# Rework of the FFN down-projection schedule: weight-split order in pass 1, gain products and closing norm work in pass 2, and the block order entering the second FFN

A Trainium2 kernel in Tile, reviewed for correctness before it was run.

## The reference

~~~python
import math
import jax, jax.numpy as jnp
from jax import lax
import numpy as np
D_MODEL = 1024
BATCH = 1
SEQ = 512
DEPTH = 2
N_A = DEPTH // 2
N_B = DEPTH - N_A
POOL_WINDOWS = (2, 4, 8, 16)
N_POOL_GROUPS = len(POOL_WINDOWS)
GROUP_CH = D_MODEL // N_POOL_GROUPS
HEAD_DIM = 64
N_Q_HEADS = D_MODEL // HEAD_DIM
N_KV_HEADS = 4
Q_PER_KV = N_Q_HEADS // N_KV_HEADS
WINDOW = 128
BLOCK = 128
ROPE_THETA = 10000.0
ATTN_SCALE = 1.0 / math.sqrt(HEAD_DIM)
NEG_INF = -1e30
D_FF = 2816
CONV_WIDTH = 3
RMS_EPS = 1e-6
kernel_name = "yoco_pool_swa_sink_hybrid"
def rms_norm(x, g):
    xf = x.astype(jnp.float32)
    y = xf * lax.rsqrt(jnp.mean(xf * xf, axis=-1, keepdims=True) + RMS_EPS)
    return (y * g.astype(jnp.float32)).astype(x.dtype)
def pool_mixer(h, w_pool, scale):
    B, S, D = h.shape
    hf = h.astype(jnp.float32)
    csum = jnp.concatenate([jnp.zeros((B, 1, D), jnp.float32), jnp.cumsum(hf, axis=1)], axis=1)
    t = jnp.arange(1, S + 1)
    diffs = []
    for gi, w in enumerate(POOL_WINDOWS):
        sl = slice(gi * GROUP_CH, (gi + 1) * GROUP_CH)
        lo = jnp.maximum(t - w, 0)
        cnt = jnp.minimum(t, w).astype(jnp.float32)
        mean = (csum[:, 1:, sl] - csum[:, lo, sl]) / cnt[None, :, None]
        diffs.append(mean - hf[..., sl])
    d = jnp.stack(diffs, axis=2).astype(h.dtype)
    y = jnp.einsum('bsgc,gcd->bsgd', d, w_pool).reshape(B, S, D)
    return y * scale
def conv_glu_ffn(h, w_in, conv_w, conv_b, w_out):
    S = h.shape[1]
    u = h @ w_in
    up = jnp.pad(u, ((0, 0), (CONV_WIDTH - 1, 0), (0, 0)))
    u = sum(conv_w[k] * up[:, k:k + S] for k in range(CONV_WIDTH)) + conv_b
    gate, val = jnp.split(u, 2, axis=-1)
    return (jax.nn.gelu(gate, approximate=True) * val) @ w_out
def rope(x, cos, sin):
    xf = x.astype(jnp.float32)
    x1, x2 = jnp.split(xf, 2, axis=-1)
    return jnp.concatenate([x1 * cos - x2 * sin, x2 * cos + x1 * sin], axis=-1).astype(x.dtype)
def rope_tables(positions):
    inv_freq = 1.0 / (ROPE_THETA ** (jnp.arange(0, HEAD_DIM, 2, dtype=jnp.float32) / HEAD_DIM))
    ang = positions.astype(jnp.float32)[..., None] * inv_freq
    return jnp.cos(ang)[:, :, None, :], jnp.sin(ang)[:, :, None, :]
def band_blocks(t):
    B, S = t.shape[:2]
    nb = S // BLOCK
    tb = t.reshape(B, nb, BLOCK, N_KV_HEADS, HEAD_DIM)
    prev = jnp.pad(tb, ((0, 0), (1, 0), (0, 0), (0, 0), (0, 0)))[:, :-1]
    return jnp.concatenate([prev, tb], axis=2).astype(jnp.float32)
def swa_sink_attention(q, kk, vv, sinks):
    B, S = q.shape[:2]
    nb = S // BLOCK
    qb = q.reshape(B, nb, BLOCK, N_KV_HEADS, Q_PER_KV, HEAD_DIM).astype(jnp.float32) * ATTN_SCALE
    s = jnp.einsum('bnqhgd,bnkhd->bnhgqk', qb, kk)
    qi = jnp.arange(BLOCK)[:, None]
    kj = jnp.arange(2 * BLOCK)[None, :]
    rel = BLOCK + qi - kj
    blk = jnp.arange(nb)[:, None, None]
    valid = (rel >= 0) & (rel < WINDOW) & (blk * BLOCK + kj - BLOCK >= 0)
    s = jnp.where(valid[None, :, None, None], s, NEG_INF)
    sink = sinks.astype(jnp.float32).reshape(N_KV_HEADS, Q_PER_KV)[None, None, :, :, None, None]
    m = jnp.maximum(jnp.max(s, axis=-1, keepdims=True), sink)
    p = jnp.exp(s - m)
    denom = jnp.sum(p, axis=-1) + jnp.exp(sink - m)[..., 0]
    o = jnp.einsum('bnhgqk,bnkhd->bnhgqd', p, vv) / denom[..., None]
    o = o.transpose(0, 1, 4, 2, 3, 5).reshape(B, S, N_Q_HEADS * HEAD_DIM)
    return o.astype(q.dtype)
def setup_inputs(seed: int = 0) -> dict:
    key = jax.random.key(seed)
    ks = jax.random.split(key, 20)
    f32 = jnp.float32
    D, F = D_MODEL, D_FF
    HQD, HKVD = N_Q_HEADS * HEAD_DIM, N_KV_HEADS * HEAD_DIM
    def gain(k, shape):
        return 1.0 + 0.05 * jax.random.normal(k, shape, f32)
    x = jax.random.normal(ks[0], (BATCH, SEQ, D), f32)
    positions = jnp.broadcast_to(jnp.arange(SEQ, dtype=jnp.int32)[None, :], (BATCH, SEQ))
    return {
        "x": x,
        "positions": positions,
        "mix_pre_g": gain(ks[1], (DEPTH, D)),
        "mix_post_g": gain(ks[2], (DEPTH, D)),
        "pool_w": jax.random.normal(ks[3], (N_A, N_POOL_GROUPS, GROUP_CH, GROUP_CH), f32) * GROUP_CH ** -0.5,
        "pool_scale": 1.0 + 0.1 * jax.random.normal(ks[4], (N_A, D), f32),
        "kv_norm_g": gain(ks[5], (D,)),
        "w_kv": jax.random.normal(ks[6], (D, 2 * HKVD), f32) * D ** -0.5,
        "w_q": jax.random.normal(ks[7], (N_B, D, HQD), f32) * D ** -0.5,
        "w_o": jax.random.normal(ks[8], (N_B, HQD, D), f32) * HQD ** -0.5,
        "sinks": jax.random.normal(ks[9], (N_B, N_Q_HEADS), f32),
        "ffn_pre_g": gain(ks[10], (DEPTH, D)),
        "ffn_post_g": gain(ks[11], (DEPTH, D)),
        "ffn_w_in": jax.random.normal(ks[12], (DEPTH, D, 2 * F), f32) * D ** -0.5,
        "ffn_conv_w": jax.random.normal(ks[13], (DEPTH, CONV_WIDTH, 2 * F), f32) * CONV_WIDTH ** -0.5,
        "ffn_conv_b": 0.01 * jax.random.normal(ks[14], (DEPTH, 2 * F), f32),
        "ffn_w_out": jax.random.normal(ks[15], (DEPTH, F, D), f32) * F ** -0.5,
    }
def reference(x, positions, mix_pre_g, mix_post_g, pool_w, pool_scale, kv_norm_g, w_kv,
              w_q, w_o, sinks, ffn_pre_g, ffn_post_g, ffn_w_in, ffn_conv_w, ffn_conv_b, ffn_w_out):
    B, S, D = x.shape
    cos, sin = rope_tables(positions)
    kk = vv = None
    for layer in range(DEPTH):
        h = rms_norm(x, mix_pre_g[layer])
        if layer < N_A:
            m = pool_mixer(h, pool_w[layer], pool_scale[layer])
        else:
            if layer == N_A:
                hkv = rms_norm(x, kv_norm_g)
                kv = (hkv @ w_kv).reshape(B, S, 2, N_KV_HEADS, HEAD_DIM)
                k_shared = rope(kv[:, :, 0], cos, sin)
                kk, vv = band_blocks(k_shared), band_blocks(kv[:, :, 1])
            j = layer - N_A
            q = rope((h @ w_q[j]).reshape(B, S, N_Q_HEADS, HEAD_DIM), cos, sin)
            m = swa_sink_attention(q, kk, vv, sinks[j]) @ w_o[j]
        x = x + rms_norm(m, mix_post_g[layer])
        f = conv_glu_ffn(rms_norm(x, ffn_pre_g[layer]), ffn_w_in[layer], ffn_conv_w[layer],
                         ffn_conv_b[layer], ffn_w_out[layer])
        x = x + rms_norm(f, ffn_post_g[layer])
    return x
_drawn_inputs = setup_inputs
def setup_inputs(seed=0):
    import zlib
    import numpy as np
    out = dict(_drawn_inputs(seed))
    spreads = {}
    factors = {'sinks': 2.681, 'ffn_conv_b': 3.54}
    for name, (base, spread) in spreads.items():
        noise = np.random.default_rng([zlib.crc32(name.encode()), seed]).standard_normal(out[name].shape)
        drawn = base * np.exp(spread * noise) if base else spread * noise
        out[name] = __import__('jax').numpy.asarray(drawn.astype(out[name].dtype))
    for name, factor in factors.items():
        out[name] = (out[name] * factor).astype(out[name].dtype)
    return out
~~~

## The kernel before

This version passed the check below.

Parts that the change does not touch are left out, as marked.

~~~python
import math
from contextlib import ExitStack
import numpy as np
import concourse.bass as bass
import concourse.tile as tile
from concourse import mybir
F32 = mybir.dt.float32
F32R = mybir.dt.float32r
I32 = mybir.dt.int32
AF = mybir.ActivationFunctionType
ALU = mybir.AluOpType
PSUM = bass.MemoryType.PSUM
P = 128
S = 512
D = 1024
NB = S // P
KC = D // P
FF = 2816
NF = FF // P
NH = 16
NKV = 4
HD = 64
WINDOWS = (2, 4, 8, 16)
EPS = 1e-6
SCALE = 1.0 / math.sqrt(HD)
NEG = -1e30
THETA = 10000.0
NP = NF // 2
U_POOL = 0
U_IN = (1, 53)
U_D1 = (23, 75)
U_D2 = (34, 86)
U_D3 = (37, 89)
U_K, U_V, U_Q, U_O = 43, 44, 45, 49
N_UNITS = 95
READY = (U_K, U_V, U_Q, U_Q + 1, U_IN[1], U_IN[1] + 1)
N_SLOTS = 3
W_OUT = (23, 66)
W_SHIFT = -9
C_ID = 0
C_GAIN = 128
C_LATE = C_GAIN + 24
C_MASK = C_LATE
C_FREQ = C_MASK + 256
C_CONV = C_FREQ + 32
C_END = C_CONV + 2 * 44 * 4
EDGE = max(WINDOWS)
TWO_PI = 2.0 * math.pi
MAGIC = 12582912.0
# ... lines 50 to 58 left out
def build(nc, tc, ctx, a, out):
    ctx_mix = ExitStack()
    pw = ctx.enter_context(tc.tile_pool(name="pw", bufs=N_SLOTS))
    pc = ctx.enter_context(tc.tile_pool(name="pc", bufs=1))
    ps = ctx.enter_context(tc.tile_pool(name="ps", bufs=8, space=PSUM))
    pd = ctx.enter_context(tc.tile_pool(name="pd", bufs=1, space=bass.MemoryType.DRAM))
    def bank(name):
        return ps.tile([P, 512], F32, tag="ps", name=name)
    warm = pc.tile([P, P], F32, tag="t4", name="warm", bufs=3)
    nc.vector.memset(warm, 1.0)
    row = pc.tile([P, D], F32, tag="bc", name="row", bufs=2)
    nc.vector.memset(row, 0.0)
    nc.sync.dma_start(row[0:1], a["pool_scale"])
    x = [pc.tile([P, D], F32, tag="x", name=f"x{b}", bufs=4) for b in range(NB)]
    def new_xT(name):
        h = pc.tile([P, NB, KC, P], F32R, tag="xTh", name=f"xTh_{name}")
        l = pc.tile([P, NB, KC, P], F32R, tag="xTl", name=f"xTl_{name}")
# ... lines 76 to 79 left out
    cst = pc.tile([P, C_FREQ], F32, tag="cst", name="cst")
# ... lines 81 to 87 left out
    def load_conv(l):
        convs[l] = pc.tile([P, 44 * 4], F32, tag="conv", name=f"conv{l}")
# ... lines 90 to 94 left out
    mhalf = pc.tile([P, 1], F32, tag="mhalf", name="mhalf")
    nc.gpsimd.memset(mhalf, -0.5)
    raws, slots, homes = {}, {}, {}
    def dram(name, n, dt=F32):
        return pd.tile([P, n], dt, tag=name, name=name)
# ... lines 100 to 102 left out
    def source(i):
        for l in range(2):
            if U_D1[l] <= i < U_D2[l]:
                p = i - U_D1[l]
                return 2048, [(0, a["ws"][W_OUT[l] + p][:, 0:512]), (512, sums[l][p][:, :])]
            if U_D2[l] <= i < U_D3[l]:
# ... lines 109 to 111 left out
            if U_D3[l] <= i < U_D3[l] + 6:
                m = i - U_D3[l]
                q = range(2 * m, min(2 * m + 2, NP))
                return len(q) * 1024, [((p % 2) * 1024, a["ws"][W_OUT[l] + p][:, 1024:2048]) for p in q]
        return 2048, [(0, a["ws"][i if i < U_D1[0] else i + W_SHIFT])]
    def load(i):
        if i in raws or i in ready or i >= N_UNITS:
            return
        r = pw.tile([P, 2048], F32, tag="raw", name=f"raw{i}", bufs=2)
# ... lines 121 to 123 left out
    def new_slot(i):
        pool, t = homes.get(i, (pw, ""))
        return tuple(pool.tile([P, 2048], F32R, tag=n + t, name=f"{n}{i}") for n in ("wh", "wl"))
    def prepare(i, h):
        r = pc.tile([P, 1024], F32, tag="t4", name=f"r{i}_{h}", bufs=3)
        hi = pc.tile([P, 1024], F32R, tag="t4", name=f"h{i}_{h}", bufs=3)
# ... lines 130 to 134 left out
        for k in range(4 if i < U_IN[1] else 0):
            c = slice(k * 256, (k + 1) * 256)
            g = gain_col(1 if i >= U_Q else 2, h * 4 + k)
            nc.scalar.activation(hi[:, c], r[:, c], AF.Identity, scale=g)
            nc.vector.scalar_tensor_tensor(r[:, c].bitcast(F32R), r[:, c], g, hi[:, c].bitcast(F32), ALU.mult, ALU.subtract)
        nc.sync.dma_start(ready[i][0][:, s], hi.bitcast(F32))
        nc.sync.dma_start(ready[i][1][:, s], r)
    def scale(i, q):
        load(i)
        o = C_GAIN + (1 if i >= U_Q else 2) * KC + 2 * q
        r3 = raws[i][:, q * 512 : (q + 1) * 512].rearrange("p (k c) -> p k c", k=2)
        nc.gpsimd.tensor_tensor(r3, r3, cst[:, o : o + 2].unsqueeze(2).to_broadcast([P, 2, 256]), ALU.mult)
    deferred = []
    def piece(i, q, low=None, defer=False):
# ... lines 149 to 163 left out
    def split(i):
# ... lines 165 to 189 left out
        for k in (1, 2):
            load(i + k)
    def ahead(i, n=N_SLOTS):
        for k in range(i, i + n):
            split(k)
    def bcast_row(ap, name):
        t = pc.tile([P, D], F32, tag="bc", name=name, bufs=2)
        nc.sync.dma_start(t, ap.partition_broadcast(P))
        return t
    def square(junk, src, ss, h, first):
        nc.scalar.activation(junk, src, AF.Square, scale=1.0 / math.sqrt(D), accum_out=ss[:, h : h + 1])
        if first:
            nc.gpsimd.tensor_scalar(ss[:, h : h + 1], ss[:, h : h + 1], EPS, None, ALU.add)
    def new_ss(name):
        return pc.tile([P, 4], F32, tag="ss", name=f"ss_{name}", bufs=6)
    def rstd_end(ss):
        nc.gpsimd.tensor_tensor(ss[:, 2:3], ss[:, 0:1], ss[:, 1:2], ALU.add)
        nc.gpsimd.tensor_tensor(ss[:, 3:4], ss[:, 2:3], mhalf, ALU.pow)
        return ss[:, 3:4]
# ... lines 209 to 215 left out
    def post_norm(b, acc, grow, name, pool=None):
        if pool is None:
            ts_ = halves(pc.tile([P, D], F32, tag="t4", name=f"pt_{name}{b}", bufs=3))
        else:
            ts_ = [pool.tile([P, 512], F32, tag="qT", name=f"pt_{name}{b}_{h}", bufs=2) for h in range(2)]
        r = rstd_of(acc, ts_, f"p_{name}{b}")
        gs, xs = halves(grow), halves(x[b])
        for h in range(2):
            nc.vector.tensor_tensor(ts_[h], acc[h], gs[h], ALU.mult)
        for h in range(2):
            nc.vector.scalar_tensor_tensor(xs[h], ts_[h], r, xs[h], ALU.mult, ALU.add)
    xna, xnr = {}, {}
    def pre_a(b):
        xna[b] = pc.tile([P, D], F32, tag="t4", name=f"xn_a{b}", bufs=3)
        xnr[b] = rstd_of(halves(x[b]), halves(xna[b]), f"n_a{b}")
    def pre_b(b):
        for h in range(2):
            o, i = halves(xna[b])[h], halves(x[b])[h]
            if b < 2:
                nc.scalar.activation(o, i, AF.Identity, scale=xnr[b])
            else:
                nc.vector.tensor_scalar(o, i, xnr[b], None, ALU.mult)
    def pre_norm(b, grow, name):
        xn = pc.tile([P, D], F32, tag="t4", name=f"xn_{name}{b}", bufs=3)
        r = rstd_of(halves(x[b]), halves(xn), f"n_{name}{b}")
        for h in range(2):
            o, i = halves(xn)[h], halves(x[b])[h]
            nc.vector.scalar_tensor_tensor(o, i, r, halves(grow)[h], ALU.mult, ALU.mult)
        return xn
    def transpose_in(b, xn, xT, name):
# ... lines 246 to 258 left out
    pm = ctx_mix.enter_context(tc.tile_pool(name="mix", bufs=1, reuse_waits="tile"))
    band = pm.tile([P, 4, 2 * P + EDGE], F32, tag="band", name="band")
# ... lines 261 to 267 left out
    load(U_IN[0])
    pre_row = bcast_row(a["ffn_pre_g"][0], "fpre0")
    load(U_IN[0] + 1)
    nc.sync.dma_start(cst[:, C_LATE:C_FREQ], a["cst"][:, C_LATE:C_FREQ])
# ... lines 272 to 278 left out
    wp = pm.tile([P, 8, 256], F32, tag="wp", name="wp")
    xns, xnf = {}, {}
    def mix_norm(b):
        xm = pm.tile([P, D], F32, tag="xm", name=f"xm{b}", bufs=NB)
        r = rstd_of(halves(x[b]), halves(xm), f"m{b}")
        for h in range(2):
            nc.vector.tensor_scalar(halves(xm)[h], halves(x[b])[h], r, None, ALU.mult)
        xns[b] = xm
    parts = [pm.tile([P, D], F32R, tag=f"row{i}", name=f"row{i}") for i in range(2)]
    one = pm.tile([P, P], F32R, tag="one", name="one")
# ... lines 289 to 292 left out
    def mix_weights():
# ... lines 294 to 297 left out
        for c in range(8):
            g = c // 2
            nc.vector.scalar_tensor_tensor(wp[:, c, :], pr[:, c * 256 : (c + 1) * 256], gain_col(0, c),
                                           scale_row[g // 2][:, (g % 2) * 256 : (g % 2 + 1) * 256], ALU.mult, ALU.mult)
    def mix_pool(b):
        d = pm.tile([P, D], F32, tag="d", name=f"d{b}", bufs=2)
# ... lines 304 to 327 left out
    def mix_pre(b):
        xnf[b] = pre_norm(b, pre_row, "f0")
    def mix_T(b):
        transpose_in(b, xnf[b], xT, "f0")
    def low(i, q):
        piece(i, q, nc.gpsimd)
# ... lines 334 to 366 left out
    def start0():
        yield 0, (0, 2)
        mix_T(2)
        yield 1, (0, 2), (0,)
        mix_T(3)
        ctx_mix.close()
        yield 1, (0, 2), (1,)
        ahead(U_IN[0])
        rope_tables()
        yield 0, (2, 4)
        yield 1, (2, 4)
    sin_t = pc.tile([P, NB, 32], F32, tag="sin", name="sin_t")
    cos_t = pc.tile([P, NB, 32], F32, tag="cos", name="cos_t")
    def rope_tables():
        small = pc.tile([P, 32 + 2 * NB], F32, tag="t4", name="freq", bufs=3)
# ... lines 382 to 384 left out
        rp = pc.tile([P, 4, NB, 32], F32, tag="t4", name="rope_tmp", bufs=3)
        ang, n, nh, r = (rp[:, i] for i in range(4))
        nc.sync.dma_start(freq, a["cst"][:, C_FREQ:C_CONV])
        for b in range(NB):
            nc.vector.tensor_scalar(ang[:, b, :], freq, posf[:, b : b + 1], None, ALU.mult)
        nc.vector.tensor_scalar(n, ang, 1.0 / TWO_PI, MAGIC, ALU.mult, ALU.add)
        nc.vector.tensor_scalar(n, n, MAGIC, None, ALU.subtract)
        nc.vector.tensor_scalar(nh, n, 2.0 ** -11, MAGIC, ALU.mult, ALU.add)
        nc.vector.tensor_scalar(nh, nh, MAGIC, 2.0 ** 11, ALU.subtract, ALU.mult)
        nc.vector.tensor_tensor(n, n, nh, ALU.subtract)
        pieces = _pieces(TWO_PI, 11, 4)
        src = ang
        for c in pieces:
            nc.vector.scalar_tensor_tensor(r, nh, -c, src, ALU.mult, ALU.add)
            src = r
        for c in pieces:
            nc.vector.scalar_tensor_tensor(r, n, -c, r, ALU.mult, ALU.add)
        pi_f = 3.1415925
        nc.vector.tensor_scalar(r, r, pi_f, -pi_f, ALU.min, ALU.max)
        nc.scalar.activation(sin_t, r, AF.Sin)
        nc.vector.scalar_tensor_tensor(ang, r, -1.0, r, ALU.mult, ALU.max)
        nc.vector.tensor_scalar(ang, ang, -1.0, math.pi / 2, ALU.mult, ALU.add)
        nc.scalar.activation(cos_t, ang, AF.Sin)
    def up(l, xT, j, accs, blks, sides=(0, 1)):
# ... lines 409 to 424 left out
    def ffn(l, xT, accs, post_row):
        with tc.tile_pool(name=f"ffn{l}", bufs=1, reuse_waits="tile") as pf:
            G2 = pf.tile([P, NP, 3, 256], F32, tag="G2", name=f"G2_{l}")
            with tc.tile_pool(name=f"ffn{l}a", bufs=1, reuse_waits="tile") as p1:
                first(l, xT, accs, p1, G2)
                X = pass1(l)
            with tc.tile_pool(name=f"ffn{l}b", bufs=1, reuse_waits="tile") as p2:
                pass2(l, p2, G2, X, post_row)
    g_parts, G1s = {}, {}
    def first(l, xT, accs, p1, G2):
        G1 = G1s[l] = p1.tile([P, NP * 768 + 256], F32, tag="G1", name=f"G1_{l}")
        def w4(name, dt=F32):
            return p1.tile([P, 1024], dt, tag="w4", name=name, bufs=5)
        def conv(t, u, ch):
            nc.scalar.activation(t, u, AF.Identity, bias=conv_col(l, ch, 3), scale=conv_col(l, ch, 2))
            nc.vector.scalar_tensor_tensor(t[:, 1:], u[:, : S - 1], conv_col(l, ch, 1), t[:, 1:], ALU.mult, ALU.add)
            nc.vector.scalar_tensor_tensor(t[:, 2:], u[:, : S - 2], conv_col(l, ch, 0), t[:, 2:], ALU.mult, ALU.add)
        def act(j):
            p, odd = divmod(j, 2)
# ... lines 444 to 450 left out
                g, tg, tv = G2[:, p, 0:3:2, :], *(v.rearrange("p (h t) -> p h t", h=2) for v in (tg, tv))
            else:
                g = G1[:, o : o + 512]
            nc.vector.tensor_tensor(g, tg, tv, ALU.mult)
        def g_sums(p):
            o = p * 768
            s2, a11, s1 = (G1[:, o + k * 256 : o + (k + 1) * 256] for k in (1, 2, 3))
            nc.gpsimd.tensor_tensor(s1, s1, G2[:, p, 2, :], ALU.add)
            nc.gpsimd.tensor_tensor(s2, s1, a11, ALU.subtract)
            nc.gpsimd.tensor_tensor(G2[:, p, 1, :], G2[:, p, 0, :], s2, ALU.subtract)
        def w_sums(p):
            q = [w4(f"q{l}_{p}_{i}") for i in range(2)]
            for i in range(2):
                nc.sync.dma_start(q[i], a["ws"][W_OUT[l] + p][:, i * 1024 : (i + 1) * 1024])
            (b11, b12), (b21, b22) = halves(q[0]), halves(q[1])
            nc.gpsimd.tensor_tensor(b22, b22, b12, ALU.subtract)
            nc.gpsimd.tensor_tensor(b12, b12, b11, ALU.subtract)
            nc.gpsimd.tensor_tensor(b11, b11, b22, ALU.add)
            nc.gpsimd.tensor_tensor(b21, b21, b11, ALU.subtract)
            nc.sync.dma_start(sums[l][p][:, 0:1024], q[0])
            nc.sync.dma_start(sums[l][p][:, 1024:1536], b22)
            nc.sync.dma_start(sums4[l][p // 4][:, (p % 4) * 512 : (p % 4 + 1) * 512], b21)
        def split1(p):
            o = p * 768
            nc.vector.tensor_tensor(G1[:, o : o + 256], G2[:, p, 2, :], G1[:, o + 256 : o + 512], ALU.subtract)
            h, lo = w4(f"gh_{l}_{p}", F32R), w4(f"gl_{l}_{p}", F32R)
            nc.scalar.copy(h, G1[:, o : o + 1024])
            nc.vector.tensor_tensor(lo, G1[:, o : o + 1024], h.bitcast(F32), ALU.subtract)
            g_parts[l, 1, p] = (h, lo)
        g_parts[l, 1] = split1
        for j in range(NF):
            if j >= len(accs):
                up(l, xT, j, accs, (0, NB))
            if j % 2 == 0:
                w_sums(j // 2)
            if j >= NF - 2:
                split1(j - (NF - 2))
            act(j)
            if l == 0 and j >= 3 and j % 3 != 2 and j < 21:
                k = (j - 3) // 3 * 2 + j % 3
                prepare(READY[k // 2], k % 2)
            if j % 2:
                g_sums(j // 2)
            ahead(U_IN[l] + j)
    def product(unit, w, g, go, acc, is_, start, stop):
        hi, lo = slots[unit]
        ws = slice(w, w + 512)
        for i in is_:
            gs = slice(go + i * P, go + (i + 1) * P)
            mm3(acc[i], g[0][:, gs], g[1][:, gs], hi[:, ws], lo[:, ws], start, stop)
    def pass1(l):
        split1 = g_parts[l, 1]
        X = {q: [bank(f"dn{l}_{q}_{i}") for i in range(2)] for q in (1, 6, 5, 7)}
        of = {1: (0, 512), 6: (512, 256), 5: (1024, 768), 7: (1536, 0)}
        NT = 2
        def make(q, p):
            w, go = of[q]
            product(U_D1[l] + p, w, g_parts[l, 1, p], go, X[q], (0, 1), p == 0, p == NP - 1)
        for p in range(NP - NT):
            split1(p + 2)
            for q in of:
                make(q, p)
            ahead(U_D1[l] + p)
        for q in of:
            for p in range(NP - NT, NP):
                make(q, p)
        return X
    def pass2(l, p2, G2, X, post_row):
        Z12 = pc.tile([P, D], F32, tag="bc", name=f"Z12_{l}", bufs=2)
        Z11 = pc.tile([P, D], F32, tag="t4", name=f"Z11_{l}", bufs=3)
        Z2 = pc.tile([P, 4 * D], F32, tag="xTh", name=f"Z2_{l}")
        gx = pc.tile([P, 4 * D], F32R, tag="xTl", name=f"gx_{l}")
        Z = {"11": halves(Z11), "12": halves(Z12), "21": halves(Z2[:, 0:D]), "22": halves(Z2[:, D : 2 * D])}
        gains = halves(post_row)
        G = {}
        def split2(n, m):
            k = min(4 if n == 2 else 2, NP - (4 if n == 2 else 2) * m)
            if n == 2 and m < 2:
                h, lo = (gx[:, (2 * m + c) * 1024 : (2 * m + c + 1) * 1024] for c in range(2))
            else:
                h, lo = (p2.tile([P, 1024], F32R, tag="g", name=f"{c}{n}_{l}_{m}", bufs=8) for c in ("gh", "gl"))
            if n == 2:
                g = G2[:, 4 * m : 4 * m + k, 2, :]
                o = [t[:, : k * 256].rearrange("p (k t) -> p k t", t=256) for t in (h, lo)]
            else:
                g = G2[:, 2 * m : 2 * m + k, 0:2, :].rearrange("p k q t -> p k (q t)")
                o = [t[:, : k * 512].rearrange("p (k t) -> p k t", t=512) for t in (h, lo)]
            nc.scalar.copy(o[0], g)
            nc.vector.tensor_tensor(o[1], g, o[0].bitcast(F32), ALU.subtract)
            G[n, m] = (h, lo)
        homes[U_D2[l] + 1] = homes[U_D3[l] + 2] = homes[U_D3[l] + 5] = (p2, "x")
        for t in ("whx", "wlx"):
            p2.tile([P, 2048], F32R, tag=t, name=f"first_{t}{l}")
        todo = [(2, 0), (2, 1), (2, 2), *((3, m) for m in range(6))]
        def soon(k):
            if k < len(todo):
                n, m = todo[k]
                split((U_D2 if n == 2 else U_D3)[l] + m)
                split2(n, m)
        def add(z, i, q):
            nc.vector.tensor_tensor(Z[z][i], Z[z][i], X[q][i], ALU.add)
        soon(0)
        for i in range(2):
            nc.scalar.copy(Z["11"][i], X[1][i])
            nc.vector.tensor_tensor(Z["21"][i], Z["11"][i], X[6][i], ALU.add)
        soon(1)
        for i in range(2):
            nc.vector.tensor_tensor(Z["12"][i], Z["21"][i], X[5][i], ALU.add)
        for q in (4, 2, 3):
            X[q] = [bank(f"dn{l}_{q}_{i}") for i in range(2)]
        ss, rs = {}, {}
        def square_of(z, i, q):
            b = i + (2 if z[0] == "2" else 0)
            first = b not in ss
            if first:
                ss[b] = new_ss(f"p_f{l}{b}")
            square(X[q][i], Z[z][i], ss[b], int(z[1]) - 1, first)
        def gain(z, i):
            nc.vector.tensor_tensor(Z[z][i], Z[z][i], gains[int(z[1]) - 1], ALU.mult)
        def root(b):
            rs[b] = rstd_end(ss[b])
        def update(b):
            r = rs[b]
            for h in range(2):
                xs = halves(x[b])[h]
                nc.vector.scalar_tensor_tensor(xs, Z[f"{b // 2 + 1}{h + 1}"][b % 2], r, xs, ALU.mult, ALU.add)
                if l == 1:
                    nc.sync.dma_start(out[b][:, h * 512 : (h + 1) * 512], xs)
        def then(f, b):
            if l == 0:
                f(b)
        for m in range(3):
            for p in range(4 * m, min(4 * m + 4, NP)):
                product(U_D2[l] + m, (p % 4) * 512, G[2, m], (p % 4) * 256, X[4], (0, 1), p == 0, p == NP - 1)
            soon(m + 2)
            if m < 2:
                nc.vector.tensor_tensor(Z["22"][m], Z["12"][m], X[7][m], ALU.add)
                add("21", m, 7)
                square_of("22", m, 7)
            else:
                for i in range(2):
                    gain("22", i)
        of = {3: (512, 256), 2: (0, 0)}
        def make(q, p, is_):
            w, go = of[q]
            o = p % 2
            product(U_D3[l] + p // 2, o * 1024 + w, G[3, p // 2], o * 512 + go, X[q], is_, p == 0, p == NP - 1)
        NT = 3
        for p in range(NP - NT):
            for q in of:
                make(q, p, (0, 1))
            if p == 0:
                for i in range(2):
                    add("21", i, 4)
                    square_of("21", i, 4)
                    root(2 + i)
                soon(5)
                for i in range(2):
                    gain("21", i)
                soon(6)
                for i in range(2):
                    update(2 + i)
            if p == 2:
                then(pre_a, 2)
                then(pre_b, 2)
                soon(7)
                then(pre_a, 3)
                then(pre_b, 3)
            if p == 5:
                soon(8)
                then(split, U_K)
            if p == 7:
                then(split, U_V)
                then(to_attention, 2)
        for i in range(2):
            for q in of:
                for p in range(NP - NT, NP):
                    make(q, p, (i,))
                if i == 0 and q == 3:
                    then(to_attention, 3)
        add("12", 0, 3)
        square_of("12", 0, 3)
        add("11", 0, 2)
        square_of("11", 0, 2)
        root(0)
        gain("12", 0)
        gain("11", 0)
        add("12", 1, 3)
        square_of("12", 1, 3)
        update(0)
        add("11", 1, 2)
        square_of("11", 1, 2)
        root(1)
        gain("12", 1)
        gain("11", 1)
        then(pre_a, 0)
        update(1)
        then(pre_b, 0)
        then(pre_a, 1)
        then(pre_b, 1)
    accs = ffn_start(0, xT, start0())
    post_row = bcast_row(a["ffn_post_g"][0], "fpost0")
    nxt = {}
    def to_attention(b):
        if "xT" not in nxt:
            nxt["xT"] = new_xT("a")
        transpose_in(b, xna[b], nxt["xT"], "a")
    ffn(0, xT, accs, post_row)
    load_conv(1)
    xTa = nxt["xT"]
    with tc.tile_pool(name="att", bufs=1, reuse_waits="tile") as pa:
        kT = [pa.tile([P, NKV, S], F32R, tag=f"kT{i}", name=f"kT{i}") for i in range(2)]
        V = [pa.tile([P, NB, 256], F32R, tag=f"V{i}", name=f"V{i}") for i in range(2)]
        sink = pa.tile([P, NH], F32, tag="sink", name="sink")
        nc.sync.dma_start(sink, a["sinks"][0].partition_broadcast(P))
        nsink = pa.tile([P, NH], F32, tag="nsink", name="nsink")
        nc.gpsimd.tensor_scalar(nsink, sink, -1.0, None, ALU.mult)
        tab = pa.tile([P, 1], F32, tag="tab", name="tab")
        pa.tile([P, 88], F32, tag="space1", name="space1")
        def proj(u, b, name):
            hi, lo = slots[u]
            hi3 = hi.rearrange("p (k c) -> p k c", k=KC)
            lo3 = lo.rearrange("p (k c) -> p k c", k=KC)
            acc = bank(name)
            for k in range(KC):
                mm3(acc[:, 0:256], xTa[0][:, b, k, :], xTa[1][:, b, k, :], hi3[:, k, :], lo3[:, k, :], k == 0, k == KC - 1)
            return acc
        def rotate(acc, b, name):
            q4 = acc[:, 0:256].rearrange("p (h s c) -> p h s c", h=4, s=2)
            A = pa.tile([P, 4, 2, 32], F32, tag="rA", name=f"rA_{name}", bufs=2)
            B = pa.tile([P, 4, 2, 32], F32, tag="rB", name=f"rB_{name}", bufs=2)
            q8 = acc[:, 0:256].rearrange("p (h c) -> p h c", c=32)
            cb = cos_t[:, b, :].unsqueeze(1).to_broadcast([P, 8, 32])
            sb = sin_t[:, b, :].unsqueeze(1).to_broadcast([P, 8, 32])
            nc.vector.tensor_tensor(A.rearrange("p h s c -> p (h s) c"), q8, cb, ALU.mult)
            nc.vector.tensor_tensor(B.rearrange("p h s c -> p (h s) c"), q8, sb, ALU.mult)
            nc.gpsimd.tensor_tensor(A[:, :, 0, :], A[:, :, 0, :], B[:, :, 1, :], ALU.subtract)
            nc.gpsimd.tensor_tensor(A[:, :, 1, :], A[:, :, 1, :], B[:, :, 0, :], ALU.add)
            return A.rearrange("p h s c -> p h (s c)")
        def k_block(b):
            R = rotate(proj(U_K, b, f"kp{b}"), b, f"k{b}")
            st = pa.tile([P, 4, 2, HD], F32, tag="st", name=f"kst{b}", bufs=3)
            nc.scalar.copy(st, R.unsqueeze(2).to_broadcast([P, 4, 2, HD]))
            return st
        def k_T(b, st):
            pt = bank(f"kt{b}")
            for h in range(4):
                nc.tensor.transpose(pt[:, h * P : (h + 1) * P], st[:, h, :, :].rearrange("p s c -> p (s c)"), ident)
            hi, lo = (kT[i][:, :, b * P : (b + 1) * P] for i in range(2))
            pv = pt.rearrange("p (h t) -> p h t", h=4)
            nc.scalar.copy(hi, pv)
            nc.vector.tensor_tensor(lo, pv, hi.bitcast(F32), ALU.subtract)
        def v_block(b):
            acc = proj(U_V, b, f"vp{b}")
# ... lines 705 to 708 left out
        def q_parts(g, b, R):
            st = pa.tile([P, 4, 2, HD], F32R, tag="st", name=f"qst{g}{b}", bufs=3)
# ... lines 711 to 714 left out
        def q_T(g, b, st):
# ... lines 716 to 719 left out
            qT = pa.tile([P, 512], F32R, tag="qT", name=f"qT{g}{b}", bufs=2)
            nc.scalar.copy(qT, pt)
            return qT
        def scores(g, b, qT, between):
# ... lines 724 to 727 left out
            Pt = pc.tile([P, 4, 256], F32, tag="t4", name=f"P{g}{b}", bufs=3)
            st = pa.tile([P, 3, 4], F32, tag="stat", name=f"stat{g}{b}", bufs=3)
# ... lines 730 to 739 left out
            for hp in range(2):
# ... lines 741 to 743 left out
                for i in range(2):
                    h = hp * 2 + i
                    hh = g * 4 + h
                    nc.vector.tensor_tensor_reduce(
                        out=Pt[:, h, 0:w], in0=sp[:, i * 256 : i * 256 + w], in1=mk_, scale=-SCALE,
                        scalar=nsink[:, hh : hh + 1], op0=ALU.add, op1=ALU.min, accum_out=nm[:, h : h + 1])
                    nc.scalar.activation(Pt[:, h, 0:w], Pt[:, h, 0:w], AF.Exp, bias=nm[:, h : h + 1],
                                         scale=-1.0, accum_out=dn[:, h : h + 1])
            nc.gpsimd.tensor_tensor(ex, nm, sink[:, g * 4 : g * 4 + 4], ALU.add)
            return Pt, st, w
        def sink_exp(st):
            nc.scalar.activation(st[:, 2, :], st[:, 2, :], AF.Exp)
        def add_sink(st):
            nc.gpsimd.tensor_tensor(st[:, 1, :], st[:, 1, :], st[:, 2, :], ALU.add)
        def normalise(Pt, st, w):
            dn = st[:, 1, :]
            nc.vector.reciprocal(dn, dn)
            for h in range(4):
                eng = nc.gpsimd if h == 3 else nc.vector
                eng.tensor_scalar(Pt[:, h, 0:w], Pt[:, h, 0:w], dn[:, h : h + 1], None, ALU.mult)
        def p_T(g, b, Pt):
            nk = 1 if b == 0 else 2
            res = []
            for i in range(nk):
# ... lines 768 to 770 left out
                hi = pa.tile([P, 512], F32R, tag="PTh", name=f"PTh{g}{b}{i}", bufs=4)
                lo = pa.tile([P, 512], F32R, tag="PTl", name=f"PTl{g}{b}{i}", bufs=4)
# ... lines 773 to 777 left out
        def pv(g, b, PT):
# ... lines 779 to 785 left out
            if key not in o32:
                o32[key] = pa.tile([P, 512], F32, tag="o32", name=f"o32_{g // 2}{b}", bufs=8)
# ... lines 788 to 805 left out
        v_block(1)
        acc, xnf = {}, {}
        def o_split(pair, b):
            t = o32[pair, b]
            if pair:
                hi, lo = (pa.tile([P, 512], F32R, tag=n, name=f"{n}o{b}", bufs=4) for n in ("PTh", "PTl"))
            else:
                hl = pc.tile([P, D], F32R, tag="bc", name=f"o_parts{b}", bufs=2)
# ... lines 814 to 817 left out
        def o_proj(pair, b, o, hs=(0, 1)):
            hi, lo = o
            for h in hs:
                if pair == 0:
                    acc.setdefault(b, []).append(bank(f"op{b}{h}"))
                for i in range(4):
                    wh, wl = slots[U_O + pair * 2 + i // 2]
                    ns = slice((i % 2) * 1024 + h * 512, (i % 2) * 1024 + (h + 1) * 512)
                    mm3(acc[b][h], hi[:, i * P : (i + 1) * P], lo[:, i * P : (i + 1) * P], wh[:, ns], wl[:, ns],
                        pair == 0 and i == 0, pair == 1 and i == 3)
        steps = [(g, b) for g in range(NKV) for b in range(NB)]
        rot, qst, qTs, Ps, PTs = {}, {}, {}, {}, {}
# ... lines 830 to 839 left out
        pa.tile([P, 80], F32, tag="space2", name="space2")
        rot[0] = q_proj(*steps[0])
        R = q_rot(0)
        qst[0] = q_parts(*steps[0], R)
        q_low(qst[0], R)
        rot[1] = q_proj(*steps[1])
        R = q_rot(1)
        qst[1] = q_parts(*steps[1], R)
        q_low(qst[1], R)
        k_T(0, kst[0])
        k_T(1, kst[1])
        rot[2] = q_proj(*steps[2])
        qTs[0] = q_T(*steps[0], qst[0])
        scale(*todo[0][0])
        for i in range(n_s + 3):
            if i + 2 < n_s:
                R = q_rot(i + 2)
            if i < n_s:
                for k, t in enumerate(todo[i]):
                    piece(*t, nc.gpsimd if k and i < n_s - 3 else nc.vector, defer=True)
                def between():
                    if i + 1 < n_s:
                        qTs[i + 1] = q_T(*steps[i + 1], qst[i + 1])
                    if i + 2 < n_s:
                        qst[i + 2] = q_parts(*steps[i + 2], R)
                Ps[i] = scores(*steps[i], qTs[i], between)
            if 0 <= i - 1 < n_s:
                add_sink(Ps[i - 1][1])
            if i + 1 < n_s and todo[i + 1][0][0] < U_O:
                scale(*todo[i + 1][0])
            if i + 2 < n_s:
                q_low(qst[i + 2], R)
            if 0 <= i - 1 < n_s:
                normalise(*Ps[i - 1])
            if i < n_s:
                deferred.pop(0)()
            if 0 <= i - 2 < n_s:
                PTs[i - 2] = p_T(*steps[i - 2], Ps[i - 2][0])
            if i < n_s:
                sink_exp(Ps[i][1])
            if i in early:
                os[0, early[i]] = o_split(0, early[i])
            if i in fill:
                o_proj(0, fill[i][0], os[0, fill[i][0]], (fill[i][1],))
            if 0 <= i - 3 < n_s:
                pv(*steps[i - 3], PTs[i - 3])
            if i + 3 < n_s:
                rot[i + 3] = q_proj(*steps[i + 3])
            for b, h in fill_late.get(i, ()):
                o_proj(0, b, os[0, b], (h,))
            while deferred:
                deferred.pop(0)()
        post_row = bcast_row(a["mix_post_g"][1], "mpost1")
        pre_row = bcast_row(a["ffn_pre_g"][1], "fpre1")
        xT = new_xT("f1")
        for b in range(NB):
            os[1, b] = o_split(1, b)
        for b in range(NB):
            if b < 2:
                split(U_IN[1] + b)
            o_proj(1, b, os[1, b], (0,))
            if b == 3:
                transpose_in(1, xnf[1], xT, "f1")
            o_proj(1, b, os[1, b], (1,))
            if b == 2:
                transpose_in(0, xnf[0], xT, "f1")
            post_norm(b, acc[b], post_row, "m1", pa)
            xnf[b] = pre_norm(b, pre_row, "f1")
    def start1():
        yield 0, (0, 2)
        transpose_in(2, xnf[2], xT, "f1")
        yield 1, (0, 2)
        transpose_in(3, xnf[3], xT, "f1")
        ahead(U_IN[1])
        yield 0, (2, 4)
        yield 1, (2, 4)
    post_row = bcast_row(a["ffn_post_g"][1], "fpost1")
    accs = ffn_start(1, xT, start1())
    ffn(1, xT, accs, post_row)
def _band():
    s = np.arange(P)[:, None]
    t = np.arange(P)[None, :]
    out = []
    for w in WINDOWS:
        inside = (s <= t) & (s > t - w)
        diag = np.where(inside, 1.0 / w, 0.0) - (s == t)
        sub = np.where(s - P > t - w, 1.0 / w, 0.0)
        first = np.where(inside, 1.0 / np.minimum(t + 1, w), 0.0) - (s == t)
        out.append(np.concatenate([diag, sub[:, :EDGE], first], axis=1))
    return np.stack(out, axis=1).astype(np.float32)
def _constants():
    qi = np.arange(P)[:, None]
    kj = np.arange(2 * P)[None, :]
    rel = P + qi - kj
    mask = np.where((rel >= 0) & (rel < P), 0.0, NEG).astype(np.float32)
    freq = np.float32(1.0) / np.power(np.float32(THETA), np.arange(0, HD, 2, dtype=np.float32) / np.float32(HD))
    freq = np.broadcast_to(freq.astype(np.float32), (P, HD // 2))
    return np.eye(P, dtype=np.float32), mask, freq
def _layout(i):
    def cols(v):
        return v.reshape(KC, P).T
    conv = np.concatenate([i["ffn_conv_w"], i["ffn_conv_b"][:, None]], axis=1)
    conv = conv.reshape(2, 4, 2 * NF, P).transpose(3, 0, 2, 1).reshape(P, -1)
    ident, mask, freq = _constants()
    gains = [cols(i["mix_pre_g"][0]), cols(i["mix_pre_g"][1]), cols(i["kv_norm_g"])]
    cst = np.concatenate([ident] + gains + [mask, freq, conv], axis=1)
    def w_in(l):
        return i["ffn_w_in"][l].reshape(KC, P, 2, NF, P).transpose(3, 1, 0, 2, 4).reshape(NF, P, 2048)
    def w_out(l):
        return i["ffn_w_out"][l].reshape(NF // 2, 2, P, D).transpose(0, 2, 1, 3).reshape(NF // 2, P, 2048)
    def rows(w):
        return w.reshape(KC, P, -1, 256).transpose(2, 1, 0, 3).reshape(-1, P, 2048)
    w_o = i["w_o"][0].reshape(2, 2, 4, HD, D).transpose(0, 2, 1, 3, 4).reshape(4, 2, P, D)
    w_o = w_o.transpose(0, 2, 1, 3).reshape(4, P, 2048)
    pool = i["pool_w"][0].reshape(8, P, 256).transpose(1, 0, 2).reshape(1, P, 2048)
    ws = np.concatenate([pool, w_in(0), w_out(0), rows(i["w_kv"]), rows(i["w_q"][0]), w_o, w_in(1), w_out(1)])
    return {
        "x": i["x"].reshape(NB, P, D),
        "pos": i["positions"].reshape(NB, P).T,
        "cst": cst,
        "band": _band(),
        "ws": ws,
        "pool_scale": i["pool_scale"],
        "mix_post_g": i["mix_post_g"],
        "ffn_pre_g": i["ffn_pre_g"],
        "ffn_post_g": i["ffn_post_g"],
        "sinks": i["sinks"],
    }
ORDERED = {mybir.EngineType.PE, mybir.EngineType.Activation, mybir.EngineType.DVE, mybir.EngineType.Pool}
def kernel(**inputs):
    import concourse.bacc as bacc
    from concourse.bass_utils import run_bass_kernel_spmd
    nc = bacc.Bacc("TRN2", target_bir_lowering=False, num_devices=1, dynamic_dma_scratch_size=1024)
    arrays, aps = {}, {}
    for name, v in _layout({k: np.asarray(v) for k, v in inputs.items()}).items():
        v = np.ascontiguousarray(v)
        arrays[f"in_{name}_dram"] = v
        aps[name] = nc.dram_tensor(f"in_{name}_dram", v.shape, mybir.dt.from_np(v.dtype), kind="ExternalInput").ap()
    out = nc.dram_tensor("out_0_dram", (NB, P, D), F32, kind="ExternalOutput").ap()
# ... lines 979 to 984 left out
~~~

## The change

The change shortens the stretches in which the PE waits on the vector and scalar engines around the two FFNs. Pass 1 prepares the next weight unit before it splits activations. In pass 2 the gain products of blocks 0 and 1 go to the spare upper half of `Z2`, so gain no longer has to wait for the square that reads the same data, and the tail becomes a uniform loop. The norm and transpose work for block 3, and for blocks 2 and 3 ahead of the second FFN, moves to places where the PE has other work.

~~~diff
--- before.py
+++ after.py
@@ -506,12 +506,12 @@
         def make(q, p):
             w, go = of[q]
             product(U_D1[l] + p, w, g_parts[l, 1, p], go, X[q], (0, 1), p == 0, p == NP - 1)
         for p in range(NP - NT):
+            ahead(U_D1[l] + p)
             split1(p + 2)
             for q in of:
                 make(q, p)
-            ahead(U_D1[l] + p)
         for q in of:
             for p in range(NP - NT, NP):
                 make(q, p)
         return X
@@ -564,17 +564,19 @@
             first = b not in ss
             if first:
                 ss[b] = new_ss(f"p_f{l}{b}")
             square(X[q][i], Z[z][i], ss[b], int(z[1]) - 1, first)
+        Y = {(z, i): Z2[:, (4 + k) * 512 : (5 + k) * 512] for k, (z, i) in enumerate((z, i) for z in ("11", "12") for i in range(2))}
         def gain(z, i):
-            nc.vector.tensor_tensor(Z[z][i], Z[z][i], gains[int(z[1]) - 1], ALU.mult)
+            nc.vector.tensor_tensor(Y.get((z, i), Z[z][i]), Z[z][i], gains[int(z[1]) - 1], ALU.mult)
         def root(b):
             rs[b] = rstd_end(ss[b])
         def update(b):
             r = rs[b]
             for h in range(2):
                 xs = halves(x[b])[h]
-                nc.vector.scalar_tensor_tensor(xs, Z[f"{b // 2 + 1}{h + 1}"][b % 2], r, xs, ALU.mult, ALU.add)
+                z = f"{b // 2 + 1}{h + 1}", b % 2
+                nc.vector.scalar_tensor_tensor(xs, Y.get(z, Z[z[0]][z[1]]), r, xs, ALU.mult, ALU.add)
                 if l == 1:
                     nc.sync.dma_start(out[b][:, h * 512 : (h + 1) * 512], xs)
         def then(f, b):
             if l == 0:
@@ -614,36 +616,31 @@
                 then(pre_a, 2)
                 then(pre_b, 2)
                 soon(7)
                 then(pre_a, 3)
-                then(pre_b, 3)
             if p == 5:
                 soon(8)
+                then(pre_b, 3)
                 then(split, U_K)
             if p == 7:
                 then(split, U_V)
                 then(to_attention, 2)
         for i in range(2):
             for q in of:
                 for p in range(NP - NT, NP):
                     make(q, p, (i,))
-                if i == 0 and q == 3:
+                if i == 0 and q == 2:
                     then(to_attention, 3)
-        add("12", 0, 3)
-        square_of("12", 0, 3)
-        add("11", 0, 2)
-        square_of("11", 0, 2)
-        root(0)
-        gain("12", 0)
-        gain("11", 0)
-        add("12", 1, 3)
-        square_of("12", 1, 3)
-        update(0)
-        add("11", 1, 2)
-        square_of("11", 1, 2)
-        root(1)
-        gain("12", 1)
-        gain("11", 1)
+        for i in range(2):
+            add("12", i, 3)
+            square_of("12", i, 3)
+            gain("12", i)
+            if i:
+                update(0)
+            add("11", i, 2)
+            square_of("11", i, 2)
+            gain("11", i)
+            root(i)
         then(pre_a, 0)
         update(1)
         then(pre_b, 0)
         then(pre_a, 1)
@@ -899,18 +896,21 @@
                 split(U_IN[1] + b)
             o_proj(1, b, os[1, b], (0,))
             if b == 3:
                 transpose_in(1, xnf[1], xT, "f1")
+                xnf[2] = pre_norm(2, pre_row, "f1")
             o_proj(1, b, os[1, b], (1,))
             if b == 2:
                 transpose_in(0, xnf[0], xT, "f1")
             post_norm(b, acc[b], post_row, "m1", pa)
-            xnf[b] = pre_norm(b, pre_row, "f1")
+            if b != 2:
+                xnf[b] = pre_norm(b, pre_row, "f1")
     def start1():
         yield 0, (0, 2)
         transpose_in(2, xnf[2], xT, "f1")
-        yield 1, (0, 2)
+        yield 1, (0, 2), (0,)
         transpose_in(3, xnf[3], xT, "f1")
+        yield 1, (0, 2), (1,)
         ahead(U_IN[1])
         yield 0, (2, 4)
         yield 1, (2, 4)
     post_row = bcast_row(a["ffn_post_g"][1], "fpost1")
~~~

## The check

The check is the build for the chip, then a run in the instruction-level simulator with its race detector on. The run must end, and the outputs must be finite and agree with the reference within bounds. The ways it can end:

A. it passes
B. a data race: two accesses to the same memory (SBUF, PSUM or DRAM) that nothing orders, a PSUM bank conflict among them
C. a semaphore race: a wait that different increments can meet, or an increment or clear that is not ordered with a wait and can change what the wait sees
D. deadlock or hang: instructions wait on each other for ever, whether the build finds the cycle, the simulator stops, or the run times out
E. NaN or inf turns up in an output or on the way
F. wrong values: finite, but they differ from the reference by more than the check allows
G. a read of memory that was never written or still holds another tile's data, or an access out of bounds
H. the build refuses the kernel: no space, an operand or instruction that the hardware rules do not allow, or a check of the builder such as low-precision accumulation
I. the chip stops the program with an error

## The review, before the run

**Least trusted place: the lifetime of `Z2` in layer 0.**

`Z2` is `pc.tile([P, 4 * D], F32, tag="xTh", ...)`. Pool `pc` has `bufs=1`, and neither this call nor the one in `new_xT` overrides it. Tag `xTh` therefore has one slot of 4096 fp32 columns. `Z2_0` shares it with `xTh_a`, which `to_attention` creates on its first call.

Before the change, only columns 0..2047 of `Z2` were used ("21" and "22"). Their last access was `update(2 + i)` at `p == 0` of the last product loop. `then(to_attention, 2)` at `p == 7` could then take the slot.

After the change, `Y` maps ("11",0), ("11",1), ("12",0), ("12",1) to columns 2048, 2560, 3072 and 3584. The ranges are in bounds and disjoint from "21"/"22". Their writers are `gain("12", i)` and `gain("11", i)`, and their readers are `update(0)` and `update(1)`. All of these stand after the product loops, so `Z2_0` now lives until `update(1)`.

`to_attention(2)` still stands at `p == 7`, and `to_attention(3)` stands inside the tail. Both write `xTh_a` before that point in program order.

The resulting waits:
- The first write of `xTh_a`, evacuating the transposes of block 2, needs the slot and so needs the release of `Z2_0`.
- That release needs `update(1)` on DVE, which needs `rs[1]` from `root(1)` on Pool.
- `root(1)` needs `square_of("12", 1, 3)` and `square_of("11", 1, 2)` on ACT. These need the DVE adds before them.
- Those ACT and DVE instructions stand behind the evacuation in their own streams. `ORDERED` names PE, Activation, DVE and Pool, which suggests that these streams keep code order.

Whether ACT or DVE does the first evacuation, the awaited work sits behind it. The elided body of `transpose_in` does not matter for this. The cycle closes at l = 0. Layer 1 is free of it, because `then` does nothing there. Only a scheduler free to hoist the whole tail above the evacuation would escape.

**Other places checked**

- `ahead(U_D1[l] + p)` at the top of the trip: trip p newly splits unit U_D1+p+2 into the slot of U_D1+p-1. Its readers, `make(q, p-1)`, were emitted one trip earlier. At p = 0 the slot is that of the last `w_in` unit, already consumed by `up(l, xT, 21)`. The last trip, p = 8, reaches U_D1+10, the final unit. Safe.
- `w4` has five slots. `split1(p+2)` may wait for `make(q, p)`, which needs only `split1(p)` and unit U_D1+p. Both come earlier in code. No cycle.
- The order of `raw` loads is unchanged. The `sums` reads still follow their writes in `w_sums`.
- Tag `xTl`: `gx` holds G[2,0] and G[2,1], finished before the U_D3 loop. Its slot is free for `xTl_a`.
- Tag `t4`, three slots: Z11, xn_a2 and xn_a3 fill them. `pre_a(0)` and `pre_a(1)` find slots once Z11 or the transposed blocks are released. Safe apart from the cycle above.
- Numerics: `square_of` reads the ungained Z after the add. `gain` writes Y, and `update` reads the same Y key because `b % 2` equals b for blocks 0 and 1. Blocks 2 and 3 fall back to Z. `root(i)` follows both squares of its block.
- PSUM: the tail reads X[3][i] and X[2][i] after their last products. Tile orders those through data dependences.
- `pre_norm(2)` at `b == 3` follows `post_norm(2)` in trip 2, and `xnf[2]` is set before `start1` uses it.
- `yield 1, (0, 2), (0,)` followed by `(1,)` copies the form already in `start0`. Both sides are produced before blocks 2..4.

Chances: A 4%, B 1%, C 0.5%, D 91%, E 0.5%, F 1%, G 1%, H 0.8%, I 0.2%.

Forecast: D.

## The result

The version deadlocked.

~~~text
DeadlockException: Deadlock detected!
Tile xTh_a_3139 (needed by I-3146, InstTensorCopy from kernel.py::253) is waiting for a slot of tag 'xTh' of pool 'pc' (bufs=1); all of that tag's slots are held by Z2_0_2806.
Tile raw49_3942 (needed by I-3943, InstDMACopy from kernel.py::122) is waiting for a slot of tag 'raw' of pool 'pw' (bufs=2); all of that tag's slots are held by raw47_3430, raw48_3497.
If the tiles on a line above must be live at the same time, raise bufs= for their tag or give some of them another tag.
  line 979, in kernel: with tile.TileContext(nc, schedule_with_timeline_sim=True) as tc:
~~~

## The repair

A later version passed the same check. Against the failing version:

~~~diff
--- before.py
+++ after.py
@@ -559,19 +559,20 @@
         for q in (4, 2, 3):
             X[q] = [bank(f"dn{l}_{q}_{i}") for i in range(2)]
         ss, rs = {}, {}
         def square_of(z, i, q):
             b = i + (2 if z[0] == "2" else 0)
             first = b not in ss
             if first:
                 ss[b] = new_ss(f"p_f{l}{b}")
             square(X[q][i], Z[z][i], ss[b], int(z[1]) - 1, first)
-        Y = {(z, i): Z2[:, (4 + k) * 512 : (5 + k) * 512] for k, (z, i) in enumerate((z, i) for z in ("11", "12") for i in range(2))}
+        Y = {(z, i): Z2[:, (4 + k) * 512 : (5 + k) * 512]
+             for k, (z, i) in enumerate((z, i) for z in ("11", "12") for i in range(2)) if l == 1}
         def gain(z, i):
             nc.vector.tensor_tensor(Y.get((z, i), Z[z][i]), Z[z][i], gains[int(z[1]) - 1], ALU.mult)
         def root(b):
             rs[b] = rstd_end(ss[b])
         def update(b):
             r = rs[b]
             for h in range(2):
                 xs = halves(x[b])[h]
                 z = f"{b // 2 + 1}{h + 1}", b % 2
@@ -627,25 +628,30 @@
         for i in range(2):
             for q in of:
                 for p in range(NP - NT, NP):
                     make(q, p, (i,))
                 if i == 0 and q == 2:
                     then(to_attention, 3)
         for i in range(2):
             add("12", i, 3)
             square_of("12", i, 3)
-            gain("12", i)
             if i:
                 update(0)
+            if l:
+                gain("12", i)
             add("11", i, 2)
             square_of("11", i, 2)
-            gain("11", i)
+            if l:
+                gain("11", i)
             root(i)
+            if not l:
+                gain("12", i)
+                gain("11", i)
         then(pre_a, 0)
         update(1)
         then(pre_b, 0)
         then(pre_a, 1)
         then(pre_b, 1)
     accs = ffn_start(0, xT, start0())
     post_row = bcast_row(a["ffn_post_g"][0], "fpost0")
     nxt = {}
     def to_attention(b):
~~~

## Which parts matter

Each of these was run through the same check:

- only the part of the repair at lines 568 to 568 (from `Y = {(z, i): Z2[:, (4 + k) * 512 : (5 + k) * 512] for k, (z, i) in enu`) of the failing version: passed the check
- only the part of the repair at lines 636 to 643 (from `gain("12", i)`) of the failing version: deadlocked, as before

## Why

**The fault.** The line `Y = {(z, i): Z2[:, (4 + k) * 512 : (5 + k) * 512] ...}` places the gain products of "11" and "12" in columns 2048 to 4095 of `Z2`, for both layers. `Z2` is allocated in `pc` with `tag="xTh"`. That pool has `bufs=1`, and `new_xT` takes its `xTh` tile from the same tag. The tag therefore has one slot, and a tile holds it until its last access in any column.

**Code order in layer 0.**
1. The holder comes first. `Z2_0` is first written early in `pass2`, by the add into `Z["21"][i]`.
2. `update(2 + i)` at `p == 0` of the `U_D3` product loop reads "21" and "22". Before the change this was the last use of the tile.
3. The waiter comes next. That loop runs `range(NP - NT)` = `range(8)`, so `p == 7` is its last trip. There `then(to_attention, 2)` calls `new_xT("a")` and `transpose_in`, whose evacuation makes the first write of `xTh_a`.
4. The tail comes last. `gain("12", i)` and `gain("11", i)` write `Y`, and `update(0)` and `update(1)` read it. These are now the last accesses of `Z2_0`.

**The cycle.** The evacuation needs the slot, so it waits for the release of `Z2_0`. The release waits for `update(1)`, two vector instructions later in code.

That update needs `root(1)`, which needs two squares on the scalar engine, which need two vector adds. All of these also stand later than the evacuation. Whichever of the two engines holds the first evacuation, work that the release needs is queued behind it.

The first tile line of the message states exactly this pair: `xTh_a_3139`, needed at kernel.py line 253, which is among the left-out lines 246 to 258 right after `def transpose_in`, against `Z2_0_2806`.

**The second tile line of the message.** `raw47` and `raw48` hold both `raw` slots, and `raw49` waits. Unit 49 is `U_O`, and units 47 and 48 are `U_Q + 2` and `U_Q + 3`. Holders and waiter follow their normal order in code, and the pieces that consume 47 and 48 belong to the attention part, after the stalled transposes. It reads as a consequence of the first wait. The runs support this: a repair that touches no `raw` tile clears both lines.

**The repair.** The condition `if l == 1` leaves `Y` empty in layer 0. `Y.get` then falls back to `Z`, so the gains go in place into `Z11` and `Z12`, and the updates read them there. The last access of `Z2_0` moves back to `update(3)` at `p == 0`, ahead of the first `to_attention`.

This part alone passed. It cures the fault, because the overlap of the two lifetimes is gone. Layer 1 may keep `Y`: `then` does nothing there, and no `xTh` tile follows.

The reordering of `gain` and `update` in the tail, run alone, deadlocked as before. It moves instructions that all still come after the waiter, so it cannot shorten the lifetime enough.

The remaining edits of the change are kept in the passing version and are not the cause. These are `ahead` at the top of the pass 1 trip, the move of `pre_b` for block 3, `to_attention(3)` at `q == 2`, the move of `pre_norm` for block 2 into trip `b == 3`, and the `start1` order.

**Not settled.** The message does not name the engine of `I-3146`. The use made of `ORDERED` is left out, so how strictly the scheduler keeps each stream is inferred from the failure. Giving `Y` a tile of another tag in layer 0 might also work, space permitting (not run).

## On a chip

The build stops at the slot deadlock, so no program reaches a chip. If the same waits were emitted by hand, the evacuation would sit at the head of an in-order queue with the work it awaits behind it, and the kernel would hang; this rests on the Trainium skill's "TensorE: Matmul & The Clock Gate", which gives ScalarE and VectorE strict FIFO queues, and was not run.

## The review in hindsight

The review was right in both letter and cause. The deciding step was to treat the slot, and not the columns, as the thing with a lifetime: "so `Z2_0` now lives until `update(1)`", set against "`to_attention(2)` still stands at `p == 7`". It then followed the release back through `root(1)`, the squares and the adds, and showed that the cycle closes whether ACT or DVE performs the evacuation. That made the left-out body of `transpose_in` irrelevant.

It also confined the fault to layer 0, which is where the repair's `l == 1` condition draws the line. It named the one assumption left open, a scheduler free to hoist the tail above the evacuation; the run shows that this did not happen.

It did not mention the `raw` wait, which appears as the second tile line of the message. That line follows from the first wait and does not weaken the argument.

## What to carry to other kernels

Spare columns of an existing tile are not free: a use after its former last access extends the life of the whole tile, and so the hold on its slot. When a change adds a later access to a tile whose tag has one slot, find the next tile of the same tag and pool, place its first write in code order, and check that every access of the old tile comes before it. Do this for each layer separately, since here only the layer with a successor tile deadlocked. Reordering instructions that all stay behind the waiter does not help, as the run of that part alone showed.
